# Transformer layer with two feed-forward blocks and two gated attention branches

A Trainium2 kernel in Tile, and a series of changes to it. Each change is traced through the code, then its result is given.

The kernel runs a feed-forward block, a latent and a dilated attention branch that are gated and merged, and a second feed-forward block. Python generators describe each stage; `Plan` steps them through a simulated clock with ranked queues per engine, and the order in which their `write` calls run is the order in which instructions are emitted. Most matrix products split each fp32 operand into a high and a low `F32R` part and sum three products in PSUM, which ScalarE and VectorE evacuate. Most SBUF tiles share tag `u` with 30 slots, and PSUM uses two double-bank `s` slots and four `b` slots. `Tokens` and `Event` objects bound and order the work in the plan, and Tile derives the semaphores and slot waits from the emitted accesses.

## The inputs

The reference program's inputs, by name, type and shape:

~~~text
x: float32 [1, 1024, 1024]
positions: int32 [1, 1024]
ffn1_pre_g: float32 [1, 1024]
ffn1_post_g: float32 [1, 1024]
ffn1_w_gate: float32 [1, 1024, 2816]
ffn1_w_up: float32 [1, 1024, 2816]
ffn1_w_down: float32 [1, 2816, 1024]
mix_pre_g: float32 [1, 1024]
w_in: float32 [1, 1024, 4256]
b_gate: float32 [1, 2048]
q_norm_g: float32 [1, 384]
w_uq: float32 [1, 384, 768]
kv_norm_g: float32 [1, 256]
w_uk: float32 [1, 256, 512]
w_uv: float32 [1, 256, 512]
w_branch_a: float32 [1, 512, 1024]
w_branch_b: float32 [1, 512, 1024]
w_out: float32 [1, 1024, 1024]
mix_post_g: float32 [1, 1024]
ffn2_pre_g: float32 [1, 1024]
ffn2_post_g: float32 [1, 1024]
ffn2_w_gate: float32 [1, 1024, 2816]
ffn2_w_up: float32 [1, 1024, 2816]
ffn2_w_down: float32 [1, 2816, 1024]
~~~

## The kernel

This version passes the check below. Parts that the changes do not touch are left out, as marked.

~~~python
import heapq
import math
import numpy as np
import concourse.bass as bass
import concourse.tile as tile
from concourse import mybir
F32 = mybir.dt.float32
F32R = mybir.dt.float32r
I32 = mybir.dt.int32
AF = mybir.ActivationFunctionType
ALU = mybir.AluOpType
AX = mybir.AxisListType
S = 1024
D = 1024
DFF = 2816
P = 128
NT = S // P
NK = D // P
EPS = 1e-6
NEG = -1e30
MAGIC = 12582912.0
C_ID = 0
C_B1 = C_ID + 128
C_B23 = C_B1 + 3 * 256
C_SEL = C_B23 + 2 * 256
C_SELT = C_SEL + 4 * 128
C_MJ = C_SELT + 4 * 128
C_INV = C_MJ + 4
C_END = C_INV + 24
# ... lines 30 to 55 left out
    def residue(n):
        v = decimal.Decimal(n)
        return v - two_pi * (v / two_pi).to_integral_value()
# ... lines 59 to 84 left out
GATES_FROM = 5
class Event:
    def __init__(self, n=1):
        self.left, self.waiting = n, []
class Tokens:
    def __init__(self, n):
        self.free, self.waiting = n, []
class Plan:
    LAG = 0.2
    def __init__(self):
        self.now, self.seq = 0.0, 0
        self.heap, self.busy, self.queue = [], {}, {}
        self.alive = set()
    def _at(self, t, fn):
        self.seq += 1
        heapq.heappush(self.heap, (t, self.seq, fn))
    def spawn(self, gen, rank=5):
        self.alive.add(gen)
        self._at(self.now, lambda: self._step(gen, rank))
    def set(self, ev):
        ev.left -= 1
        if ev.left == 0:
            for fn in ev.waiting:
                self._at(self.now, fn)
            ev.waiting = []
    def release(self, tok, n=1):
        tok.free += n
        while tok.free > 0 and tok.waiting:
            tok.free -= 1
            self._at(self.now, heapq.heappop(tok.waiting)[2])
    def _step(self, gen, rank):
        while True:
            try:
                w = next(gen)
            except StopIteration:
                self.alive.discard(gen)
                return
            go = lambda: self._step(gen, rank)
            if isinstance(w, Event):
                if w.left <= 0:
                    continue
                w.waiting.append(go)
            elif isinstance(w, Tokens):
                if w.free > 0:
                    w.free -= 1
                    continue
                self.seq += 1
                heapq.heappush(w.waiting, (rank, self.seq, go))
            elif isinstance(w, tuple):
                self.seq += 1
                heapq.heappush(self.queue.setdefault(w[0], []), (rank, self.seq, w, go))
                self._serve(w[0])
            else:
                self._at(self.now + w, go)
            return
    def _serve(self, eng):
        q = self.queue.get(eng)
        if not q or self.busy.get(eng, 0.0) > self.now:
            return
        _, _, (_, dur, write), go = heapq.heappop(q)
        write()
        end = self.now + dur
        self.busy[eng] = end
        self._at(end, lambda: self._serve(eng))
        self._at(end + (2.0 if eng == "dma" else self.LAG), go)
    def run(self):
        while self.heap:
            self.now, _, fn = heapq.heappop(self.heap)
            fn()
        stuck = [(g.__name__, g.gi_frame.f_lineno) for g in self.alive]
        assert not stuck, f"processes wait for ever: {stuck}"
def build(tc, a, consts, out, dbg=None):
    from contextlib import ExitStack
    with ExitStack() as es:
        _build(tc, es, a, consts, out, dbg)
def _build(tc, es, a, consts, out, dbg):
    nc = tc.nc
    sb = es.enter_context(tc.tile_pool(name="sb", bufs=1))
    pp = es.enter_context(tc.tile_pool(name="pp", bufs=1, space=bass.MemoryType.PSUM))
    dr = es.enter_context(tc.tile_pool(name="dr", bufs=1, space=bass.MemoryType.DRAM))
    V, A, G, T = nc.vector, nc.scalar, nc.gpsimd, nc.tensor
# ... lines 166 to 168 left out
    NU = 30
    cnt = [0]
    def nm(s):
        cnt[0] += 1
        return f"{s}_{cnt[0]}"
    def slot(shape, dt=F32, name="u"):
        return sb.tile(shape, dt, tag="u", bufs=NU, name=nm(name))
    def half_slot(shape, dt=F32, name="t"):
        return sb.tile(shape, dt, tag="t", bufs=4, name=nm(name))
    def small(shape, dt=F32, name="m", bufs=4):
        return sb.tile(shape, dt, tag=f"m_{name}", bufs=bufs, name=nm(name))
    def two_banks():
        return pp.tile([P, 2, 512], F32, tag="s", bufs=2, name=nm("s"))
    def bank():
        return pp.tile([P, 512], F32, tag="b", bufs=4, name=nm("b"))
    def keep(shape, dt=F32, name="c"):
        return sb.tile(shape, dt, tag=name, name=name)
    S2 = Tokens(2)
    B1 = Tokens(4)
    def pe(cols, fn):
        return ("pe", cols / 2400.0, fn)
    def act(n, fn):
        return ("act", 0.1 + n * 0.00085, fn)
    def dve(n, fn):
        return ("dve", 0.07 + n * 0.00105, fn)
    def dve2(n, fn):
        return ("dve", 0.07 + n * 0.00058, fn)
    def pool(n, fn):
        return ("pool", 0.15 + n * 0.0021, fn)
    def dma(kb, fn):
        return ("dma", kb / 350.0, fn)
    def mm(o, terms):
        n = len(terms)
        for i, (l, r) in enumerate(terms):
            T.matmul(o, l, r, start=(i == 0), stop=(i == n - 1))
    def three(ah, al, bh, bl):
        return [(ah, bh), (ah, bl), (al, bh)]
# ... lines 206 to 209 left out
    V.memset(neg_half, -0.5)
    def rstd_steps(ssq, n, box):
        def write():
            v = small([P, 1], name="var")
            G.tensor_scalar(v, ssq, 1.0 / n, EPS, op0=ALU.mult, op1=ALU.add)
            r = small([P, 1], name="rstd")
            G.tensor_tensor(r, v, neg_half, op=ALU.pow)
            box.append(r)
        yield ("pool", 0.85, write)
    def row_bcast(src, n, name):
        t = slot([P, n], name=name)
        load(t, src[0:1, :].broadcast_to([P, n]))
        return t
    class XT:
        def __init__(self):
            self.h, self.l = [None, None], [None, None]
            self.ready = [Event() for _ in range(NT)]
        def half(self, hf):
            if self.h[hf] is None:
                self.h[hf] = sb.tile([P, NK, 512], F32R, tag="xh", bufs=2, name=nm("xh"))
                self.l[hf] = sb.tile([P, NK, 512], F32R, tag="xl", bufs=2, name=nm("xl"))
            return self.h[hf], self.l[hf]
    def transpose_split(src, hi, lo, n=4, rows=P):
        yield B1
        box = []
        def tr():
            b = bank()
            for i in range(n):
                T.transpose(b[:rows, i * P : (i + 1) * P], src(i), ident)
            box.append(b[:rows, : n * P].rearrange("p (n c) -> p n c", c=P))
        yield pe(n * 256, tr)
        yield act(n * P, lambda: A.copy(hi, box[0]))
        yield dve(n * P, lambda: V.tensor_sub(lo, box[0], hi))
        plan.release(B1)
    def prenorm(src, g, X, t, rank, xn=None):
        bx, rs = [], []
        def sq():
            sq_ = slot([P, D], name="xn") if xn is None else xn
            ssq = small([P, 1], name="ssq")
            A.activation(sq_, src, AF.Square, accum_out=ssq)
            bx.extend((sq_, ssq))
        yield act(D + 100, sq)
        yield from rstd_steps(bx[1], D, rs)
        xn = bx[0]
        yield dve(D, lambda: V.scalar_tensor_tensor(xn, src, rs[0], g(), op0=ALU.mult, op1=ALU.mult))
        hf, j = divmod(t, 4)
        xh, xl = X.half(hf)
        done = Event(2)
        def part(kb):
            yield from transpose_split(
                lambda i: xn[:, (4 * kb + i) * P : (4 * kb + i + 1) * P],
                xh[:, 4 * kb : 4 * kb + 4, j * P : (j + 1) * P],
                xl[:, 4 * kb : 4 * kb + 4, j * P : (j + 1) * P],
            )
            plan.set(done)
        for kb in range(2):
            spawn(part(kb), rank)
        yield done
        plan.set(X.ready[t])
    def postnorm(y, g, res_src, dst, t, box):
        bx, rs = [], []
        def ld():
            res = slot([P, D], name="res")
            load(res, res_src[t * P : (t + 1) * P, :])
            box.append(res)
        yield dma(512, ld)
        res = box[0]
        def sq():
            xn = slot([P, D], name="xn")
            ssq = small([P, 1], name="ssq")
            A.activation(xn, y, AF.Square, accum_out=ssq)
            bx.append(ssq)
            box.append(xn)
        yield act(D + 100, sq)
        yield from rstd_steps(bx[0], D, rs)
        yield dve(D, lambda: V.scalar_tensor_tensor(y, y, rs[0], g(), op0=ALU.mult, op1=ALU.mult))
        yield dve(D, lambda: V.tensor_add(res, res, y))
        spawn(iter([dma(512, lambda: load(dst[t * P : (t + 1) * P, :], res))]), 3)
    def raw_tile(w, r0, nk, c0, n):
        t = slot([P, nk, n], name="raw")
        load(t, w[r0 : r0 + nk * P, c0 : c0 + n].rearrange("(k p) c -> p k c", p=P))
        return t
    def split(src, hi, lo, n):
        yield act(n, lambda: A.copy(hi, src))
        yield pool(n, lambda: G.tensor_sub(lo, src, hi))
    class Box:
        pass
    def run_now(fn):
        fn()
        return
        yield
    NB = DFF // 256
    def ffn(X, wg, wu, wd, post, first, started=None):
        raw_tok, wd_raw_tok = Tokens(4), Tokens(1)
        w_tok, wd_tok, hid_tok = Tokens(4), Tokens(2), Tokens(3)
        ws = {(b, c, m): (Box(), Event()) for b in range(NB) for c in range(2) for m in range(2)}
        wds = {(b, c): (Box(), Event()) for b in range(NB) for c in range(2)}
        hid = {(b, c): (Box(), [Event(), Event()]) for b in range(NB) for c in range(2)}
        acc = [None] * NT
        last_done = Event()
        def prep_gu():
            yield 2.0
            for b in range(NB):
                raws = []
                got = Event(4)
                def one(m, kh):
                    yield raw_tok
                    bx = []
                    yield dma(512, lambda: bx.append(raw_tile((wg, wu)[m], 512 * kh, 4, 256 * b, 256)))
                    raws.append((m, kh, bx[0]))
                    plan.set(got)
                if b == 1:
                    yield w_tok
                for m in range(2):
                    for kh in range(2):
                        yield from one(m, kh)
                rm = {(m, kh): r for m, kh, r in raws}
                for c in range(2):
                    for m in range(2):
                        yield w_tok
                        bx, ev = ws[b, c, m]
                        wh = slot([P, NK, P], F32R, "wh")
                        wl = slot([P, NK, P], F32R, "wl")
                        bx.w = (wh, wl)
                        for kh in range(2):
                            ks = slice(4 * kh, 4 * kh + 4)
                            yield from split(rm[m, kh][:, :, c * P : (c + 1) * P], wh[:, ks, :], wl[:, ks, :], 512)
                        plan.set(ev)
                plan.release(raw_tok, 4)
        def prep_d():
            for b in range(NB):
                for c in range(2):
                    yield wd_raw_tok
                    bx, ev = wds[b, c]
                    if b == 0:
                        yield ws[0, 1, 1][1]
                        yield first
                    rb = []
                    def ld():
                        r = slot([P, D], name="rawd")
                        load(r, wd[(2 * b + c) * P : (2 * b + c + 1) * P, :])
                        rb.append(r)
                    yield dma(512, ld)
                    yield wd_tok
                    bx.h, bx.l = slot([P, D], F32R, "wdh"), slot([P, D], F32R, "wdl")
                    yield from split(rb[0], bx.h, bx.l, D)
                    plan.release(wd_raw_tok)
                    plan.set(ev)
        def epi(b, c, hf, bs):
# ... lines 359 to 362 left out
            def silu():
                bx.sg = half_slot([P, 512], name="sg")
                A.activation(bx.sg, ps[:, 0, :], AF.Silu)
            yield act(512, silu)
            def mul():
                V.tensor_mul(bx.sg, ps[:, 1, :], bx.sg)
            yield dve(512, mul)
            plan.release(S2)
            yield act(512, lambda: A.copy(hb.h[:, cs], bx.sg))
            yield dve(512, lambda: V.tensor_sub(hb.l[:, cs], bx.sg, hb.h[:, cs]))
            plan.set(ev[hf])
        def gu():
            for b in range(NB):
                order = [(c, hf) for c in range(2) for hf in range(2)]
                if b in (0, NB - 1):
                    order = [(c, hf) for hf in range(2) for c in range(2)]
                if b == NB - 1:
                    plan.release(w_tok)
                for c, hf in order:
                    hb = hid[b, c][0]
                    for t in range(4 * hf, 4 * hf + 4):
                        yield X.ready[t]
                    if not hasattr(hb, "h"):
                        yield hid_tok
                        hb.h, hb.l = slot([P, S], F32R, "hh"), slot([P, S], F32R, "hl")
                    yield S2
                    bs = Box()
                    for m in range(2):
                        wb, ev = ws[b, c, m]
                        yield ev
                        def write():
                            if m == 0:
                                bs.ps = two_banks()
                            wh, wl = wb.w
                            terms = []
                            for k in range(NK):
                                terms += three(wh[:, k, :], wl[:, k, :], X.h[hf][:, k, :], X.l[hf][:, k, :])
                            mm(bs.ps[:, m, :], terms)
                        yield pe(24 * 512, write)
                        if hf == 1:
                            plan.release(w_tok)
                    spawn(epi(b, c, hf, bs), 2)
        def evac(b, t, n, ps, ev):
            ns = slice(512 * n, 512 * n + 512)
            if b == 0:
                if acc[t] is None:
                    acc[t] = slot([P, D], name="acc")
                yield act(512, lambda: A.copy(acc[t][:, ns], ps))
            else:
                yield dve(512, lambda: V.tensor_add(acc[t][:, ns], acc[t][:, ns], ps))
            plan.release(B1)
            plan.set(ev)
        def finish(t, ev):
            yield ev
            yield from post(acc[t], t)
        def down():
            yield first
            for b in range(NB):
                for c in range(2):
                    yield wds[b, c][1]
                for t in range(NT):
                    if t % 4 == 0:
                        for c in range(2):
                            yield hid[b, c][1][t // 4]
                    if t == 4 and b == NB - 1 and started is not None:
                        plan.set(started)
                    ev = Event(2)
                    ts = slice(t * P, (t + 1) * P)
                    for n in range(2):
                        ns = slice(512 * n, 512 * n + 512)
                        yield B1
                        bs = Box()
                        def write():
                            bs.ps = bank()
                            terms = []
                            for c in range(2):
                                hb, wb = hid[b, c][0], wds[b, c][0]
                                terms += three(hb.h[:, ts], hb.l[:, ts], wb.h[:, ns], wb.l[:, ns])
                            mm(bs.ps, terms)
                        yield pe(6 * 512, write)
                        spawn(evac(b, t, n, bs.ps, ev), 1)
                    if b == NB - 1:
                        spawn(finish(t, ev), 3)
                plan.release(hid_tok, 2)
                plan.release(wd_tok, 2)
            plan.set(last_done)
        spawn(prep_gu(), 8)
        spawn(prep_d(), 8)
        spawn(gu(), 8)
        spawn(down(), 5)
        return last_done
    h1 = dr.tile([S, D], F32, name="h1")
    h2 = dr.tile([S, D], F32, name="h2")
    qn_d = dr.tile([S, 768], F32, name="qn_d")
    kv_d = dr.tile([S, 1024], F32, name="kv_d")
    dq_d = dr.tile([S, 512], F32, name="dq_d")
    dk_d = dr.tile([S, 512], F32, name="dk_d")
    dv_d = dr.tile([S, 512], F32, name="dv_d")
    lg_d = dr.tile([2 * D, S], F32, name="lg_d")
    oa_d = dr.tile([512, S], F32, name="oa_d")
    ob_d = dr.tile([512, S], F32, name="ob_d")
    w_in = a["w_in"]
    X1, Xm, X2 = XT(), XT(), XT()
    gb = {}
    def gain(key, src, n, factor=None):
        def fetch():
            t = slot([P, n], name=key)
            load(t, src[0:1, :].broadcast_to([P, n]))
            gb[key] = t
        yield dma(512, fetch)
        if factor is not None:
            yield dve2(n, lambda: V.tensor_scalar(gb[key], gb[key], factor, None, op0=ALU.mult))
    def begin():
        def one(t):
            bx = []
            def ld():
                xt = slot([P, D], name="x")
                load(xt, a["x"][t * P : (t + 1) * P, :])
                bx.append(xt)
            yield dma(512, ld)
            yield from prenorm(bx[0], lambda: gb["g1"], X1, t, 3)
        spawn(one(0), 0)
        yield 0.01
        spawn(gain("g1", a["ffn1_pre_g"], D), 0)
        for t in range(1, 4):
            spawn(one(t), 1)
        yield 6.0
        for t in range(4, NT):
            spawn(one(t), 5)
    spawn(begin(), 0)
    tail1 = Event()
    norm_tok = Tokens(2)
    def post1(y, t):
        if t == 0:
            yield from gain("p1", a["ffn1_post_g"], D, 0.5)
            yield from gain("gm", a["mix_pre_g"], D)
        yield norm_tok
        bx = []
        yield from postnorm(y, lambda: gb["p1"], a["x"], h1, t, bx)
        yield from prenorm(bx[0], lambda: gb["gm"], Xm, t, 3, bx[1])
        plan.release(norm_tok)
    mj = cst[:, P : P + 4]
    inv = cst[:, P + 4 : P + 28]
    shp = [P, NT, 24]
    ct = keep(shp, F32, "ct")
    st = keep(shp, F32, "st")
    nst = keep(shp, F32, "nst")
    rot_ready = Event()
    def tables():
        yield X1.ready[NT - 1]
        def fetch():
            load(cst[:, P:], consts[:, C_MJ:C_END])
            posi = keep([P, NT], I32, "posi")
            load(posi, a["positions"][0:1, :].rearrange("o (t p) -> p (o t)", p=P))
            bx.posi = posi
        bx = Box()
        yield dma(20, fetch)
        posf = keep([P, NT], F32, "posf")
        ang, k, dg, pr, pr2 = (slot(shp, name="rt") for _ in range(5))
        ops = []
        op = ops.append
        op(lambda: V.tensor_copy(posf, bx.posi))
        op(lambda: V.tensor_tensor(ang, posf[:, :, None].broadcast_to(shp), inv[:, None, :].broadcast_to(shp), op=ALU.mult))
        def wrap(v):
            op(lambda: V.tensor_scalar(k, v, 1.0 / (2.0 * math.pi), MAGIC, op0=ALU.mult, op1=ALU.add))
            op(lambda: V.tensor_scalar(k, k, MAGIC, None, op0=ALU.subtract))
            for q in TWO_PI:
                op(lambda q=q: V.scalar_tensor_tensor(v, k, -q, v, op0=ALU.mult, op1=ALU.add))
        for e, w, r in ((20, W20, pr), (8, W8, pr2)):
            big = 1.5 * 2.0 ** (23 + e)
            op(lambda big=big: V.tensor_scalar(dg, ang, big, None, op0=ALU.add))
            op(lambda big=big: V.tensor_scalar(dg, dg, big, None, op0=ALU.subtract))
            op(lambda: V.tensor_sub(ang, ang, dg))
            op(lambda e=e: V.tensor_scalar(dg, dg, 2.0**-e, None, op0=ALU.mult))
            op(lambda r=r, w=w: V.tensor_scalar(r, dg, w[0], None, op0=ALU.mult))
            wrap(r)
            op(lambda r=r, w=w: V.scalar_tensor_tensor(r, dg, w[1], r, op0=ALU.mult, op1=ALU.add))
            op(lambda r=r, w=w: V.scalar_tensor_tensor(r, dg, w[2], r, op0=ALU.mult, op1=ALU.add))
        op(lambda: V.tensor_add(pr, pr, pr2))
        wrap(ang)
        op(lambda: V.tensor_add(ang, ang, pr))
        wrap(ang)
        for dst, shift in ((st, 0.0), (ct, math.pi / 2)):
            if shift:
                op(lambda: V.tensor_scalar(ang, ang, shift, None, op0=ALU.add))
                wrap(ang)
            op(lambda: V.tensor_scalar(k, ang, 3.1415925, -3.1415925, op0=ALU.min, op1=ALU.max))
            op(lambda dst=dst: A.activation(dst, k, AF.Sin))
        op(lambda: V.tensor_scalar(nst, st, -1.0, None, op0=ALU.mult))
        for fn in ops:
            yield dve(192, fn)
        plan.set(rot_ready)
    spawn(tables(), 4)
    ffn1_done = ffn(X1, a["ffn1_w_gate"], a["ffn1_w_up"], a["ffn1_w_down"], post1, rot_ready, tail1)
    def rope(x, t, o, f):
        hh = x.shape[1]
        cs = ct[:, t, o : o + f]
        sn, ns = st[:, t, o : o + f], nst[:, t, o : o + f]
        bc = [P, hh, f]
        def write():
            u = small([P, hh, 2, f], name="ru", bufs=2)
            w = small([P, hh, 2, f], name="rw", bufs=2)
            G.tensor_tensor(u, x, cs[:, None, None, :].broadcast_to([P, hh, 2, f]), op=ALU.mult)
            G.tensor_tensor(w[:, :, 0, :], x[:, :, 1, :], ns[:, None, :].broadcast_to(bc), op=ALU.mult)
            G.tensor_tensor(w[:, :, 1, :], x[:, :, 0, :], sn[:, None, :].broadcast_to(bc), op=ALU.mult)
            G.tensor_tensor(x, u, w, op=ALU.add)
        yield ("pool", 0.6 + hh * f * 6 * 0.0021, write)
    proj_tok = Tokens(2)
    proj_raw = Tokens(2)
    dil_ready = Event(6)
    gate_ready = [Event(4) for _ in range(8)]
# ... lines 574 to 576 left out
    def filler_weights(gi):
# ... lines 578 to 583 left out
        for c in range(2):
            yield proj_tok
            if gi < 6:
                wh, wl = slot([P, 4, 256], F32R, "wh"), slot([P, 4, 256], F32R, "wl")
                yield from split(rs[c], wh, wl, 1024)
                plan.release(proj_raw)
            else:
                wh, wl = slot([P, NK, P], F32R, "wh"), slot([P, NK, P], F32R, "wl")
                for kh in range(2):
# ... lines 593 to 598 left out
    def dil_projection(gi, turn, nxt):
# ... lines 600 to 603 left out
        for e in bx.ev:
            yield e
        done = Event(NT)
        def evac(t, ps):
            ob = []
            def cp():
                o = half_slot([P, 256], name="pj")
                if which == 0:
                    A.mul(o, ps[:, :256], 0.125)
                else:
                    A.copy(o, ps[:, :256])
                ob.append(o)
# ... lines 616 to 618 left out
            if which < 2:
                yield rot_ready
                yield from rope(
                    o.rearrange("p (h e) -> p h e", e=64)[:, :, 0:16].rearrange("p h (two f) -> p h two f", two=2),
# ... lines 623 to 625 left out
            plan.set(done)
        for t in range(NT):
            yield Xm.ready[t]
            yield B1
            hf, j = divmod(t, 4)
            js = slice(j * P, (j + 1) * P)
            bs = Box()
            def write():
                bs.ps = bank()
                terms = []
                for k in range(NK):
                    wh, wl = bx.w[k // 4]
                    terms += three(Xm.h[hf][:, k, js], Xm.l[hf][:, k, js], wh[:, k % 4, :], wl[:, k % 4, :])
                mm(bs.ps[:, :256], terms)
            yield pe(24 * 256, write)
            spawn(evac(t, bs.ps), 4)
        plan.release(proj_tok, 2)
# ... lines 643 to 645 left out
    def gate_projection(gi, turn, nxt):
# ... lines 647 to 649 left out
            def cp():
                o = half_slot([P, 512], name="lg")
                A.copy(o, ps)
                ob.append(o)
# ... lines 654 to 659 left out
        for c in range(2):
            yield bx.ev[c]
            for hf in range(2):
                yield B1
                bs = Box()
                def write(part):
                    wh, wl = bx.w[c]
                    if part == 0:
                        bs.ps = bank()
                    n = 0
                    k = part
                    for l, r in three(wh[:, k, :], wl[:, k, :], Xm.h[hf][:, k, :], Xm.l[hf][:, k, :]):
                        T.matmul(bs.ps, l, r, start=(part == 0 and n == 0), stop=(part == 7 and n == 2))
                        n += 1
                for part in range(8):
                    yield pe(3 * 512, lambda: write(part))
                spawn(evac(c, hf, bs.ps), 4)
            plan.release(proj_tok)
        plan.set(nxt)
    def filler_prep():
        yield tail1
        for gi in range(14):
            if gi == 1:
# ... lines 683 to 687 left out
    def fillers():
        turns = [Event() for _ in range(15)]
        plan.set(turns[0])
        for gi in range(14):
            yield turns[gi]
            if gi < 6:
                spawn(dil_projection(gi, turns[gi], turns[gi + 1]), 7)
            else:
                spawn(gate_projection(gi - 6, turns[gi], turns[gi + 1]), 7)
    spawn(filler_prep(), 7)
    latent_on = Event()
    mla_half, gates_on = Event(), Event()
    pd_tok = Tokens(0)
    spawn(fillers(), 7)
    kr = keep([P, NT, 32], F32, "kr")
    cth, ctl = [], []
    ct_ready = [Event(5), Event(5)]
    kv_stored = Event(NT)
    def latent():
        yield ffn1_done
        gq = sb.tile([P, 640], F32, tag="gq", name="gq")
        def lg():
            load(gq[:, 0:384], a["q_norm_g"][0:1, :].broadcast_to([P, 384]))
            load(gq[:, 384:640], a["kv_norm_g"][0:1, :].broadcast_to([P, 256]))
        yield dma(50, lg)
        cn_tok = Tokens(4)
        def compress(c0, n, wn, wide, chunks, c_first):
            ws = []
# ... lines 716 to 724 left out
            for _ in range(chunks):
                cth.append(slot([P, S], F32R, "cth"))
                ctl.append(slot([P, S], F32R, "ctl"))
            cns = [None] * NT
            cn_ready = [Event(4), Event(4)]
            def evac(t, ps):
                bx, rs = Box(), []
                def sq():
                    bx.cn = half_slot([P, n], name="cn")
                    bx.ssq = small([P, 1], name="ssq2")
                    A.activation(bx.cn, ps[:, :n], AF.Square, accum_out=bx.ssq)
                yield act(n + 100, sq)
                if wide > n:
                    yield act(32, lambda: A.copy(kr[:, t, :], ps[:, n:wide]))
                yield from rstd_steps(bx.ssq, n, rs)
                g = gq[:, c0 : c0 + n]
                yield dve(n, lambda: V.scalar_tensor_tensor(bx.cn, ps[:, :n], rs[0], g, op0=ALU.mult, op1=ALU.mult))
# ... lines 742 to 744 left out
                if wide > n:
                    yield rot_ready
                    yield from rope(kr[:, t, :].rearrange("p (h two f) -> p h two f", h=1, two=2), t, 0, 16)
            def turn(hf, c, ev):
# ... lines 749 to 757 left out
            def free(ev):
                yield ev
                plan.release(cn_tok, 4)
            for hf in range(2):
                for j in range(4):
                    t = 4 * hf + j
                    js = slice(j * P, (j + 1) * P)
                    yield Xm.ready[t]
                    yield cn_tok
                    yield B1
                    bs = Box()
                    def write():
                        bs.ps = bank()
                        terms = []
                        for k in range(NK):
                            wh, wl = ws[k // wn]
                            terms += three(Xm.h[hf][:, k, js], Xm.l[hf][:, k, js], wh[:, k % wn, :], wl[:, k % wn, :])
                        mm(bs.ps[:, :wide], terms)
# ... lines 776 to 787 left out
            def ld():
                r = slot([P, 768], name="raw")
                load(r, a["w_uq"][c * P : (c + 1) * P, :])
                bx.append(r)
# ... lines 792 to 802 left out
        def evac_q(t, qt, n, ps, ev):
            ns = slice(384 * n, 384 * n + 384)
            yield act(384, lambda: A.mul(qt[:, ns], ps[:, :384], qscale))
            plan.release(B1)
            plan.set(ev)
        def evac_k(t, kt, n, ps, ev):
            yield act(512, lambda: A.copy(kt[:, 512 * n : 512 * n + 512], ps))
            plan.release(B1)
            plan.set(ev)
# ... lines 812 to 819 left out
            def st_():
                load(qn_d[ts, :], qt)
                load(kv_d[ts, :], kt)
# ... lines 823 to 866 left out
            def ld():
                bx.n = slot([P, NT, 96], name="nat")
                if which == 0:
                    load(bx.n, qn_d[:, 96 * h : 96 * h + 96].rearrange("(t p) c -> p t c", p=P))
                else:
                    load(bx.n[:, :, 0:64], kv_d[:, 64 * h : 64 * h + 64].rearrange("(t p) c -> p t c", p=P))
                    G.tensor_copy(bx.n[:, :, 64:96], kr)
# ... lines 874 to 888 left out
        def ldv():
            hb.vn = half_slot([P, NT, 64], name="vn")
            load(hb.vn, kv_d[:, 512 + 64 * h : 512 + 64 * h + 64].rearrange("(t p) c -> p t c", p=P))
# ... lines 892 to 903 left out
        def sc():
            bx.s = two_banks()
            for n in range(2):
                ns = slice(512 * n, 512 * n + 512)
                mm(bx.s[:, n, :], three(hb.qT[0][:96, ts], hb.qT[1][:96, ts], hb.kT[0][:96, ns], hb.kT[1][:96, ns]))
        yield pe(6 * 512, sc)
        sf = bx.s.rearrange("p n c -> p (n c)")
        def mxr():
            bx.negm = small([P, 1], name="negm")
            V.tensor_reduce(bx.negm, sf, axis=AX.X, op=ALU.max, negate=True)
        yield dve(S, mxr)
        def ex():
            bx.p = slot([P, S], name="p")
            bx.den = small([P, 1], name="den")
            A.activation(bx.p, sf, AF.Exp, bias=bx.negm, accum_out=bx.den)
        yield act(S + 100, ex)
        plan.release(S2)
        def rec():
            bx.rd = small([P, 1], name="rd")
            V.reciprocal(bx.rd, bx.den)
# ... lines 924 to 962 left out
        def cp():
            bx.o = half_slot([64, 256], name="o")
            A.copy(bx.o, bx.po[64:128, :256])
# ... lines 966 to 1007 left out
        def ldq():
            bx.q = half_slot([P, NT, 64], name="qd")
            load(bx.q, dq_d[:, cs].rearrange("(t p) c -> p t c", p=P))
        def ldk():
            bx.k = slot([P, NT, 2, 64], name="kd")
            for i in range(2):
                load(bx.k[:, :, i], dk_d[:, cs].rearrange("(t p) c -> p t c", p=P))
# ... lines 1015 to 1099 left out
            def ex():
                for n in (2 * m, 2 * m + 1):
                    w = hb.p[i][n // 4][:, n % 4, :]
                    A.activation(w, w, AF.Exp, bias=negm[:, i, n : n + 1], accum_out=dn[:, i, n : n + 1])
# ... lines 1104 to 1119 left out
        def ex1():
            bx.x = bank()
            mm(bx.x[:, 0:16], [(dc.sel[:, c, :], z[:, c].rearrange("p i n -> p (i n)")) for c in range(4)])
# ... lines 1123 to 1130 left out
        def comb():
            V.tensor_max(mall, mx[:, 0, :], zz[:, 0, :])
            V.tensor_sub(ee[:, 0, :], mx[:, 0, :], mall)
            V.tensor_sub(ee[:, 1, :], zz[:, 0, :], mall)
# ... lines 1135 to 1147 left out
        def ex2():
            bx.y = bank()
            for c in range(4):
                T.matmul(bx.y[:, 8 * c : 8 * c + 8], dc.selt[:, c, :], ee[:, 1, :], start=True, stop=True)
# ... lines 1152 to 1163 left out
    def dil_out(h, hb):
# ... lines 1165 to 1188 left out
        for i in (0, 1):
# ... lines 1190 to 1198 left out
            for hh in range(2):
                yield evs[hh]
                pt = bx.pt[i, hh]
                def pv():
# ... lines 1203 to 1216 left out
                    if hh == 0:
                        jobs = [(0, 64, 7, 0, 1)] + [(0, P, b, 2 * b + 1, 2) for b in range(3)] + [(0, P, 3, 7, 1)]
                    else:
                        jobs = [(0, P, 3, 0, 1)] + [(0, P, 4 + b, 2 * b + 1, 2) for b in range(3)] + [(64, P, 7, 7, 1)]
                    for hl in range(2):
                        for q, (r0, r1, vb, n0, n) in enumerate(jobs):
# ... lines 1223 to 1228 left out
                            )
                yield pe(2048 if i else 3600, pv)
            if i == 0:
                f1 = o.ps.rearrange("p n c -> p (n c)")
                yield act(S, lambda: A.copy(oT[:64, :], f1[64:128, :]))
                yield dve(S, lambda: V.tensor_add(oT[:64, :], f1[:64, :], oT[:64, :]))
            else:
                tb = slot([P, S], name="tb")
                f2 = o.ps.rearrange("p n (c l) -> p l (n c)", l=256)
# ... lines 1238 to 1243 left out
    def dilated():
        yield mla_half
        yield dil_ready
        def ld():
            sels = slot([P, 8, P], name="sels")
            load(sels, consts[:, C_SEL:C_MJ].rearrange("p (c n) -> p c n", c=8))
            dc.sel, dc.selt = sels[:, 0:4], sels[:, 4:8]
            dc.b1 = slot([P, 3, 256], name="b1")
            load(dc.b1, consts[:, C_B1:C_B23].rearrange("p (n c) -> p n c", c=256))
            dc.b23 = sb.tile([P, 2, 256], F32, tag="gq", name="b23")
            load(dc.b23, consts[:, C_B23:C_SEL].rearrange("p (n c) -> p n c", c=256))
# ... lines 1255 to 1257 left out
        sco = [[Event(), Event()] for _ in range(8)]
        set_tok = Tokens(1)
        def preps():
            for h in range(8):
                yield set_tok
                yield from dil_prep(h, hbs[h], pre[h])
# ... lines 1264 to 1278 left out
    def merge():
        yield ob_done
        bg = keep([P, 16], F32, "bg")
        yield dma(10, lambda: load(bg, a["b_gate"][0:1, :].rearrange("o (c p) -> p (o c)", p=P)))
        m_tok, w_tok, wd_tok = Tokens(3), Tokens(2), Tokens(2)
        t_tok = Tokens(2)
        oev = [[Event(2), Event(2)] for _ in range(2)]
        blocks = [(hf, b) for hf in range(2) for b in range(4)]
# ... lines 1287 to 1289 left out
        def take(hf, br, i):
            hs = slice(512 * hf, 512 * hf + 512)
            bx = []
            def ld():
                xh, xl = Xo.half(hf)
                r = slot([P, 2, 512], name="ro")
                load(r, (oa_d, ob_d)[br][256 * i : 256 * i + 256, hs].rearrange("(k p) c -> p k c", p=P))
                bx.extend((r, xh, xl))
            yield dma(512, ld)
            k0 = 4 * br + 2 * i
# ... lines 1300 to 1306 left out
        def prep_w():
            for hf, dd in blocks:
# ... lines 1309 to 1311 left out
                for c in range(2):
                    yield w_tok
                    wh, wl = slot([P, NK, P], F32R, "wh"), slot([P, NK, P], F32R, "wl")
                    for br in range(2):
# ... lines 1316 to 1320 left out
        def prep_out():
            for hf, dd in blocks:
                for c in range(2):
                    k = 2 * dd + c
                    yield wd_tok
                    rb = []
                    def ld():
                        r = slot([P, D], name="rawo")
                        load(r, a["w_out"][k * P : (k + 1) * P, :])
                        rb.append(r)
# ... lines 1331 to 1340 left out
                def ld():
                    g_ = half_slot([P, 512], name="ga")
                    load(g_, lg_d[D * br + P * c : D * br + P * c + P, hs])
                    ga.append(g_)
# ... lines 1345 to 1356 left out
        def branches():
            for hf, dd in blocks:
                for c in (2 * dd, 2 * dd + 1):
# ... lines 1360 to 1368 left out
                    def write():
                        bs.ps = two_banks()
                        wh, wl = wb.w
                        for br in range(2):
                            terms = []
                            for k in range(4 * br, 4 * br + 4):
                                terms += three(wh[:, k, :], wl[:, k, :], Xo.h[hf][:, k, :], Xo.l[hf][:, k, :])
                            mm(bs.ps[:, br, :], terms)
                    yield pe(24 * 512, write)
                    plan.set(done)
                    plan.release(w_tok)
        def evac(acc, first, ns, ps, ev):
            if first:
                yield act(512, lambda: A.copy(acc[:, ns], ps))
            else:
                yield dve(512, lambda: V.tensor_add(acc[:, ns], acc[:, ns], ps))
            plan.release(B1)
            plan.set(ev)
        def tail(y, t, ev):
            yield ev
            yield norm_tok
            bx = []
            yield from postnorm(y, lambda: gb["pm"], h1, h2, t, bx)
            yield from prenorm(bx[0], lambda: gb["g2"], X2, t, 3, bx[1])
            plan.release(norm_tok)
        def outproj():
            acc = [None] * NT
            yield mts[0, 0][1]
            yield from gain("pm", a["mix_post_g"], D)
            yield from gain("g2", a["ffn2_pre_g"], D)
            for hf, dd in blocks:
                for c in (2 * dd, 2 * dd + 1):
                    yield mts[hf, c][1]
                    yield wod[hf, c][1]
                if hf == 1 and dd == 1:
                    plan.set(out_started)
                for j in range(4):
                    t = 4 * hf + j
                    js = slice(j * P, (j + 1) * P)
                    ev = Event(2)
                    if dd == 0:
                        acc[t] = slot([P, D], name="y")
                    for n in range(2):
                        ns = slice(512 * n, 512 * n + 512)
                        yield B1
                        bs = Box()
                        def write():
                            bs.ps = bank()
                            terms = []
                            for c in (2 * dd, 2 * dd + 1):
                                m, w = mts[hf, c][0].t, wod[hf, c][0]
                                terms += three(m[:, 0, js], m[:, 1, js], w.h[:, ns], w.l[:, ns])
                            mm(bs.ps, terms)
                        yield pe(6 * 512, write)
                        spawn(evac(acc[t], dd == 0, ns, bs.ps, ev), 2)
                    if dd == 3:
                        spawn(tail(acc[t], t, ev), 3)
                plan.release(m_tok, 2)
                plan.release(wd_tok, 2)
        spawn(takes(), 4)
        spawn(prep_w(), 5)
        spawn(prep_out(), 6)
        spawn(branches(), 6)
        spawn(outproj(), 5)
    spawn(merge(), 5)
    def post2(y, t):
        if t == 0:
            yield from gain("p2", a["ffn2_post_g"], D, 0.5)
        yield from postnorm(y, lambda: gb["p2"], h2, out, t, [])
    def second():
        yield out_started
        ffn(X2, a["ffn2_w_gate"], a["ffn2_w_up"], a["ffn2_w_down"], post2, X2.ready[NT - 1])
    spawn(second(), 5)
    plan.run()
    if dbg is not None:
        for nme, src in dict(h1=h1, h2=h2, qn=qn_d, kv=kv_d, dq=dq_d, dk=dk_d, dv=dv_d, lg=lg_d, oa=oa_d, ob=ob_d).items():
            if nme in dbg:
                load(dbg[nme], src)
_INS = [
    "x", "positions", "ffn1_pre_g", "ffn1_post_g", "ffn1_w_gate", "ffn1_w_up", "ffn1_w_down",
    "mix_pre_g", "w_in", "b_gate", "q_norm_g", "w_uq", "kv_norm_g", "w_uk", "w_uv",
    "w_branch_a", "w_branch_b", "w_out", "mix_post_g",
    "ffn2_pre_g", "ffn2_post_g", "ffn2_w_gate", "ffn2_w_up", "ffn2_w_down",
]
def kernel(**inputs):
# ... lines 1454 to 1457 left out
    for name in _INS:
        v = np.ascontiguousarray(inputs[name])
        v = v.reshape(v.shape[1:]) if v.ndim == 3 else v
        arrays[f"in_{name}_dram"] = v
        aps[name] = nc.dram_tensor(f"in_{name}_dram", v.shape, mybir.dt.from_np(v.dtype), kind="ExternalInput").ap()
    cst = _constants()
    arrays["in_consts_dram"] = cst
    consts = nc.dram_tensor("in_consts_dram", cst.shape, F32, kind="ExternalInput").ap()
    out = nc.dram_tensor("out_0_dram", (S, D), F32, kind="ExternalOutput").ap()
# ... lines 1467 to 1471 left out
~~~

## The check

Each version is built for the chip and then run in the instruction-level simulator with its race detector on. The run must end, and the outputs must be finite and agree with the reference within bounds. A version can fail by a data race (a PSUM bank conflict among them), a semaphore race, a deadlock, NaN or inf, wrong values, a read of memory that it has not written, or a refusal by the build. The simulator fills memory that was never written with NaN and refuses most reads of bytes that still belong to an earlier tile. Tile gives a tile its slot at its first write; tiles of one tag take their slots in the order in which the code first writes them, while other ready work may be reordered; a deadlock over slots is found when the kernel is built.

## Change 1, to the kernel above

This one passes the check and is taken as given; a later change starts from it.

~~~diff
--- before.py
+++ after.py
@@ -241,13 +241,13 @@
         yield act(n * P, lambda: A.copy(hi, box[0]))
         yield dve(n * P, lambda: V.tensor_sub(lo, box[0], hi))
         plan.release(B1)
-    def prenorm(src, g, X, t, rank, xn=None):
+    def prenorm(src, g, X, t, rank):
         bx, rs = [], []
         def sq():
-            sq_ = slot([P, D], name="xn") if xn is None else xn
+            xn = slot([P, D], name="xn")
             ssq = small([P, 1], name="ssq")
-            A.activation(sq_, src, AF.Square, accum_out=ssq)
-            bx.extend((sq_, ssq))
+            A.activation(xn, src, AF.Square, accum_out=ssq)
+            bx.extend((xn, ssq))
         yield act(D + 100, sq)
         yield from rstd_steps(bx[1], D, rs)
         xn = bx[0]
@@ -275,11 +275,10 @@
         yield dma(512, ld)
         res = box[0]
         def sq():
-            xn = slot([P, D], name="xn")
+            junk = slot([P, D], name="junk")
             ssq = small([P, 1], name="ssq")
-            A.activation(xn, y, AF.Square, accum_out=ssq)
+            A.activation(junk, y, AF.Square, accum_out=ssq)
             bx.append(ssq)
-            box.append(xn)
         yield act(D + 100, sq)
         yield from rstd_steps(bx[0], D, rs)
         yield dve(D, lambda: V.scalar_tensor_tensor(y, y, rs[0], g(), op0=ALU.mult, op1=ALU.mult))
@@ -299,9 +298,9 @@
         return
         yield
     NB = DFF // 256
-    def ffn(X, wg, wu, wd, post, first, started=None):
+    def ffn(X, wg, wu, wd, post, started=None):
         raw_tok, wd_raw_tok = Tokens(4), Tokens(1)
-        w_tok, wd_tok, hid_tok = Tokens(4), Tokens(2), Tokens(3)
+        w_tok, wd_tok, hid_tok = Tokens(3), Tokens(2), Tokens(3)
         ws = {(b, c, m): (Box(), Event()) for b in range(NB) for c in range(2) for m in range(2)}
         wds = {(b, c): (Box(), Event()) for b in range(NB) for c in range(2)}
         hid = {(b, c): (Box(), [Event(), Event()]) for b in range(NB) for c in range(2)}
@@ -318,8 +317,6 @@
                     yield dma(512, lambda: bx.append(raw_tile((wg, wu)[m], 512 * kh, 4, 256 * b, 256)))
                     raws.append((m, kh, bx[0]))
                     plan.set(got)
-                if b == 1:
-                    yield w_tok
                 for m in range(2):
                     for kh in range(2):
                         yield from one(m, kh)
@@ -343,7 +340,6 @@
                     bx, ev = wds[b, c]
                     if b == 0:
                         yield ws[0, 1, 1][1]
-                        yield first
                     rb = []
                     def ld():
                         r = slot([P, D], name="rawd")
@@ -374,10 +370,9 @@
         def gu():
             for b in range(NB):
                 order = [(c, hf) for c in range(2) for hf in range(2)]
-                if b in (0, NB - 1):
-                    order = [(c, hf) for hf in range(2) for c in range(2)]
                 if b == NB - 1:
                     plan.release(w_tok)
+                    order = [(c, hf) for hf in range(2) for c in range(2)]
                 for c, hf in order:
                     hb = hid[b, c][0]
                     for t in range(4 * hf, 4 * hf + 4):
@@ -416,7 +411,7 @@
             yield ev
             yield from post(acc[t], t)
         def down():
-            yield first
+            yield rot_ready
             for b in range(NB):
                 for c in range(2):
                     yield wds[b, c][1]
@@ -446,9 +441,9 @@
                 plan.release(hid_tok, 2)
                 plan.release(wd_tok, 2)
             plan.set(last_done)
-        spawn(prep_gu(), 8)
-        spawn(prep_d(), 8)
-        spawn(gu(), 8)
+        spawn(prep_gu(), 4)
+        spawn(prep_d(), 5)
+        spawn(gu(), 6)
         spawn(down(), 5)
         return last_done
     h1 = dr.tile([S, D], F32, name="h1")
@@ -499,7 +494,7 @@
         yield norm_tok
         bx = []
         yield from postnorm(y, lambda: gb["p1"], a["x"], h1, t, bx)
-        yield from prenorm(bx[0], lambda: gb["gm"], Xm, t, 3, bx[1])
+        yield from prenorm(bx[0], lambda: gb["gm"], Xm, t, 3)
         plan.release(norm_tok)
     mj = cst[:, P : P + 4]
     inv = cst[:, P + 4 : P + 28]
@@ -553,7 +548,7 @@
             yield dve(192, fn)
         plan.set(rot_ready)
     spawn(tables(), 4)
-    ffn1_done = ffn(X1, a["ffn1_w_gate"], a["ffn1_w_up"], a["ffn1_w_down"], post1, rot_ready, tail1)
+    ffn1_done = ffn(X1, a["ffn1_w_gate"], a["ffn1_w_up"], a["ffn1_w_down"], post1, tail1)
     def rope(x, t, o, f):
         hh = x.shape[1]
         cs = ct[:, t, o : o + f]
@@ -1389,7 +1384,7 @@
             yield norm_tok
             bx = []
             yield from postnorm(y, lambda: gb["pm"], h1, h2, t, bx)
-            yield from prenorm(bx[0], lambda: gb["g2"], X2, t, 3, bx[1])
+            yield from prenorm(bx[0], lambda: gb["g2"], X2, t, 3)
             plan.release(norm_tok)
         def outproj():
             acc = [None] * NT
@@ -1437,7 +1432,7 @@
         yield from postnorm(y, lambda: gb["p2"], h2, out, t, [])
     def second():
         yield out_started
-        ffn(X2, a["ffn2_w_gate"], a["ffn2_w_up"], a["ffn2_w_down"], post2, X2.ready[NT - 1])
+        ffn(X2, a["ffn2_w_gate"], a["ffn2_w_up"], a["ffn2_w_down"], post2)
     spawn(second(), 5)
     plan.run()
     if dbg is not None:
~~~

## Change 2, on top of change 1

~~~diff
--- before.py
+++ after.py
@@ -300,7 +300,7 @@
     NB = DFF // 256
     def ffn(X, wg, wu, wd, post, started=None):
         raw_tok, wd_raw_tok = Tokens(4), Tokens(1)
-        w_tok, wd_tok, hid_tok = Tokens(3), Tokens(2), Tokens(3)
+        w_tok, wd_tok, hid_tok = Tokens(4), Tokens(2), Tokens(3)
         ws = {(b, c, m): (Box(), Event()) for b in range(NB) for c in range(2) for m in range(2)}
         wds = {(b, c): (Box(), Event()) for b in range(NB) for c in range(2)}
         hid = {(b, c): (Box(), [Event(), Event()]) for b in range(NB) for c in range(2)}
@@ -317,6 +317,8 @@
                     yield dma(512, lambda: bx.append(raw_tile((wg, wu)[m], 512 * kh, 4, 256 * b, 256)))
                     raws.append((m, kh, bx[0]))
                     plan.set(got)
+                if b == 1:
+                    yield w_tok
                 for m in range(2):
                     for kh in range(2):
                         yield from one(m, kh)
@@ -370,9 +372,10 @@
         def gu():
             for b in range(NB):
                 order = [(c, hf) for c in range(2) for hf in range(2)]
+                if b in (0, NB - 1):
+                    order = [(c, hf) for hf in range(2) for c in range(2)]
                 if b == NB - 1:
                     plan.release(w_tok)
-                    order = [(c, hf) for hf in range(2) for c in range(2)]
                 for c, hf in order:
                     hb = hid[b, c][0]
                     for t in range(4 * hf, 4 * hf + 4):
@@ -486,7 +489,7 @@
             spawn(one(t), 5)
     spawn(begin(), 0)
     tail1 = Event()
-    norm_tok = Tokens(2)
+    norm_tok = Tokens(3)
     def post1(y, t):
         if t == 0:
             yield from gain("p1", a["ffn1_post_g"], D, 0.5)
~~~

The change raises `w_tok` to four with one token taken at `b == 1`, runs block 0 with `hf` outermost, and raises `norm_tok` to three. Two things are to be checked: whether three concurrent norm chains and the FFN tiles obtain `u` slots without waiting on later-written work, and whether `w_tok` covers block 0's four weight pairs and the later blocks under the `hf == 1` releases.

In the second `ffn`, block 0 with `hf` outermost needs only `X2.ready[0]` to `X2.ready[3]` for its first two groups. Four tokens let `prep_gu` set `ws[0, 1, 1]`, which starts `prep_d`. Until `X2.ready[7]` this keeps 8 `wh`/`wl`, 4 `hh`/`hl`, 4 `wdh`/`wdl` and 1 `rawd`: 17 slots. `down` waits on `rot_ready`, already set, and at rank 5 passes `branches` at 6; `prep_out` at 6 queues behind ranks 4 and 5.

One `acc` for each of `t` 0 to 3 makes 21. `merge` keeps `pm`, `g2` and four `y`, which leaves 3 of 30 slots. Each `outproj` group reads two `mts` tiles and the `h` and `l` of two `wod` pairs, 6 tiles, and `prep_out` loads a `rawo` for each pair. The ranks put `acc` writes ahead of the last of a pass's operands, so an `acc` is what finds all 30 taken. Each `y` still needs the rest of those operands, then `res` and `junk`, all first written after that `acc`. Those chains complete `X2`, and only `X2` frees the FFN's tiles. No norm chain holds a slot, so the third `norm_tok` decides nothing.

The `w_tok` count itself balances: block 0 takes four, `b == 1` keeps one, and `plan.release(w_tok)` returns it for the last block. The circle over `u` remains.

Verdict: it deadlocks.

Result: the version deadlocked.

~~~text
DeadlockException: Deadlock detected!
Tile acc_2720_15714 (needed by I-15715, InstTensorCopy from kernel.py::408) is waiting for a slot of tag 'u' of pool 'sb' (bufs=30); all of that tag's slots are held by acc_2703_15626, acc_2715_15690, g2_2444_14246, hh_2642_15240, hh_2686_15506, hl_2643_15241, hl_2687_15507, mt_2664_15353, pm_2441_14234, rawd_2698_15590, rawo_2713_15681, wdh_2690_15538, wdh_2694_15577, wdl_2691_15539, wdl_2695_15578, wh_2667_15357, wh_2674_15402, wh_2679_15449, wh_2682_15466, wl_2668_15358, wl_2675_15403, wl_2680_15450, wl_2683_15467, woh_2709_15667, woh_2717_15704, wol_2710_15668, y_2603_15037, y_2608_15060,  [cut]
[cut]
~~~

## Change 3, to the kernel above

~~~diff
--- before.py
+++ after.py
@@ -343,7 +343,6 @@
                     bx, ev = wds[b, c]
                     if b == 0:
                         yield ws[0, 1, 1][1]
-                        yield first
                     rb = []
                     def ld():
                         r = slot([P, D], name="rawd")
@@ -416,7 +415,7 @@
             yield ev
             yield from post(acc[t], t)
         def down():
-            yield first
+            yield rot_ready
             for b in range(NB):
                 for c in range(2):
                     yield wds[b, c][1]
@@ -446,9 +445,9 @@
                 plan.release(hid_tok, 2)
                 plan.release(wd_tok, 2)
             plan.set(last_done)
-        spawn(prep_gu(), 8)
-        spawn(prep_d(), 8)
-        spawn(gu(), 8)
+        spawn(prep_gu(), 4)
+        spawn(prep_d(), 5)
+        spawn(gu(), 6)
         spawn(down(), 5)
         return last_done
     h1 = dr.tile([S, D], F32, name="h1")
~~~

The change removes the wait on `first` from `prep_d`, makes `down` wait on `rot_ready`, and moves `prep_gu`, `prep_d` and `gu` to ranks 4, 5 and 6. Two things are to be checked: whether the second FFN's `wdh`, `wdl` and `acc` tiles leave `u` slots for the `tail` work completing `X2`, and whether `down` reads only weights and `hid` tiles whose events are set.

`second` starts at `out_started`, set at `if hf == 1 and dd == 1:`, with three passes of `outproj` left and `X2.ready[4]` to `X2.ready[7]` unset. `prep_gu` writes four `wh`/`wl` pairs, 8 slots, and stops at the take for `b == 1`. `gu` fills `hf` 0 of two `hid` pairs, 4 slots. `prep_d` writes two `wdh`/`wdl` pairs and one further `rawd`, 5 slots. All 17 stay until `X2` is whole.

`rot_ready` was set during the first FFN, so `down` goes on to `acc`; its rank 5 precedes `branches` at 6, and `prep_out` at 6 follows the new 4 and 5. One `acc` for each of `t` 0 to 3 makes 21. `merge` keeps `pm`, `g2` and four `y`, which leaves 3 of 30 slots. Each `outproj` group reads two `mts` tiles and the `h` and `l` of two `wod` pairs, 6 tiles, and `prep_out` loads a `rawo` for each pair. The ranks put `acc` writes ahead of the last of a pass's operands, so an `acc` is what finds no slot among 30. The `y` tiles need the rest of those operands, then `res` and `xn`, all later in `u`; without them `X2` never completes.

`down` does wait for `wds[b, c][1]` and `hid[b, c][1][t // 4]`, so it reads nothing unset. The circle over `u` is what stops the build.

Verdict: it deadlocks.

Result: the version deadlocked.

~~~text
DeadlockException: Deadlock detected!
Tile acc_2708_15702 (needed by I-15703, InstTensorCopy from kernel.py::409) is waiting for a slot of tag 'u' of pool 'sb' (bufs=30); all of that tag's slots are held by acc_2691_15614, acc_2703_15678, g2_2436_14238, hh_2630_15231, hh_2674_15494, hl_2631_15232, hl_2675_15495, mt_2652_15341, pm_2433_14226, rawd_2686_15578, rawo_2701_15669, wdh_2678_15526, wdh_2682_15565, wdl_2679_15527, wdl_2683_15566, wh_2655_15345, wh_2662_15390, wh_2667_15437, wh_2670_15454, wl_2656_15346, wl_2663_15391, wl_2668_15438, wl_2671_15455, woh_2697_15655, woh_2705_15692, wol_2698_15656, y_2581_14990, y_2586_15014,  [cut]
[cut]
~~~

## Change 4, to the kernel above

~~~diff
--- before.py
+++ after.py
@@ -318,8 +318,6 @@
                     yield dma(512, lambda: bx.append(raw_tile((wg, wu)[m], 512 * kh, 4, 256 * b, 256)))
                     raws.append((m, kh, bx[0]))
                     plan.set(got)
-                if b == 1:
-                    yield w_tok
                 for m in range(2):
                     for kh in range(2):
                         yield from one(m, kh)
@@ -343,7 +341,6 @@
                     bx, ev = wds[b, c]
                     if b == 0:
                         yield ws[0, 1, 1][1]
-                        yield first
                     rb = []
                     def ld():
                         r = slot([P, D], name="rawd")
@@ -374,10 +371,9 @@
         def gu():
             for b in range(NB):
                 order = [(c, hf) for c in range(2) for hf in range(2)]
-                if b in (0, NB - 1):
-                    order = [(c, hf) for hf in range(2) for c in range(2)]
                 if b == NB - 1:
                     plan.release(w_tok)
+                    order = [(c, hf) for hf in range(2) for c in range(2)]
                 for c, hf in order:
                     hb = hid[b, c][0]
                     for t in range(4 * hf, 4 * hf + 4):
@@ -446,9 +442,9 @@
                 plan.release(hid_tok, 2)
                 plan.release(wd_tok, 2)
             plan.set(last_done)
-        spawn(prep_gu(), 8)
-        spawn(prep_d(), 8)
-        spawn(gu(), 8)
+        spawn(prep_gu(), 4)
+        spawn(prep_d(), 5)
+        spawn(gu(), 6)
         spawn(down(), 5)
         return last_done
     h1 = dr.tile([S, D], F32, name="h1")
~~~

The change removes the `w_tok` take at `b == 1` and `prep_d`'s wait on `first`, runs block 0 with `c` outermost, and alters three spawn ranks. Two things are to be checked: whether four `w_tok` tokens, plus the last block's release, keep `wh` and `wl` within the available `u` slots, and whether `prep_d` tiles held until `first` leave slots for the work that sets it.

Before the last block, `gu` releases `w_tok` only under `if hf == 1:`. In block 0 of the second FFN `order` now puts `(0, 1)` second, and that group waits for `X2.ready[4]` to `X2.ready[7]`. Four tokens thus become four `wh`/`wl` pairs, 8 slots, with none returned. `prep_gu` releases `raw_tok` and, with no take at `b == 1`, loads four block 1 `raw` tiles before it stops at `w_tok`. `hid[0, 0]` adds `hh` and `hl`: 14. The last block's release is out of reach.

`prep_d` no longer waits for `first`: two `wdh`/`wdl` pairs and one `rawd` make 19, kept because `down` still waits for `X2.ready[7]`. Ranks 4 and 5 serve these ahead of `prep_out` at 6. `merge` holds `pm`, `g2`, four `y`, two `mts` tiles, the `h` and `l` of one `wod` pair and the `rawo` of the second: 11. All 30 are taken when the `h` of the pass's second `wod` pair is to be written.

Every `outproj` group multiplies by both pairs, so its four `b` banks cannot finish. The `y` tiles then never reach `tail`, `X2` stays incomplete, and the 19 slots never return.

Verdict: it deadlocks.

Result: the version deadlocked.

~~~text
DeadlockException: Deadlock detected!
Tile b_2705_15642 (needed by I-15643, InstMatmult from kernel.py::203) is waiting for a slot of tag 'b' of pool 'pp' (bufs=4); all of that tag's slots are held by b_2700_15609, b_2701_15616, b_2702_15624, b_2704_15634.
[cut]
~~~
